# A change to a kernel

A Trainium2 kernel in raw Bass. Each change is traced through the code before it is run; then its result is given, and at the end why.

## The inputs

From the reference program:

~~~python
D_MODEL = 1024
BATCH = 1
SEQ = 1024
DEPTH = 2
DEC_BATCH = 1
DEC_SEQ = 32
PAST_LEN = 2048
CHUNK = 64
EPS = 1e-6
DH = 64
H_A = D_MODEL // (2 * DH)
A_W = H_A * DH
H_I = 8
D_I = 64
K_TOP = 256
QBLK = 64
N_BUCKETS = 32
T5_MAX_DIST = 1024
DK_B = 128
DV_B = 128
H_B = D_MODEL // (2 * DV_B)
B_KW = H_B * DK_B
B_VW = H_B * DV_B
H_C = D_MODEL // DH
C_W = H_C * DH
C_BACK = 8
C_WIN = C_BACK * CHUNK
REL_CLIP = 128
D_FF = ((-(-8 * D_MODEL // 3) + 255) // 256) * 256
N_EVEN = (DEPTH + 1) // 2
N_ODD = DEPTH // 2
EVEN_SIZES = (A_W, A_W, A_W, H_I * D_I, D_I, H_I, B_KW, B_KW, B_VW, B_VW)
EVEN_IN = sum(EVEN_SIZES)
kernel_name = "hybrid_streaming_dsa_hgrn2_chunkband"
F32 = jnp.float32
_drawn_inputs = setup_inputs
def setup_inputs(seed: int = 0) -> dict:
    key = jax.random.key(seed)
    ks = jax.random.split(key, 26)
    def nrm(k, shape, s):
        return jax.random.normal(k, shape, F32) * s
    c_buf = min(C_WIN, PAST_LEN)
    return {
        "x_prompt": nrm(ks[0], (BATCH, SEQ, D_MODEL), 1.0),
        "x_sample": nrm(ks[1], (DEC_BATCH, DEC_SEQ, D_MODEL), 1.0),
        "c_prompt": nrm(ks[2], (BATCH, D_MODEL), 1.0),
        "c_sample": nrm(ks[3], (DEC_BATCH, D_MODEL), 1.0),
        "cache_a_k": nrm(ks[4], (N_EVEN, DEC_BATCH, PAST_LEN, H_A, DH), 1.0),
        "cache_a_v": nrm(ks[5], (N_EVEN, DEC_BATCH, PAST_LEN, H_A, DH), 1.0),
        "cache_a_kidx": nrm(ks[6], (N_EVEN, DEC_BATCH, PAST_LEN, D_I), 1.0),
        "state_b": nrm(ks[7], (N_EVEN, DEC_BATCH, H_B, DK_B, DV_B), 0.5),
        "cache_c_k": nrm(ks[8], (N_ODD, DEC_BATCH, c_buf, H_C, DH), 1.0),
        "cache_c_v": nrm(ks[9], (N_ODD, DEC_BATCH, c_buf, H_C, DH), 1.0),
        "w_ada": nrm(ks[10], (DEPTH, D_MODEL, 6 * D_MODEL), 0.3 * D_MODEL ** -0.5),
        "b_ada": nrm(ks[11], (DEPTH, 6 * D_MODEL), 0.02),
        "norm_mix": 1.0 + nrm(ks[12], (DEPTH, D_MODEL), 0.05),
        "norm_ffn": 1.0 + nrm(ks[13], (DEPTH, D_MODEL), 0.05),
        "norm_final": 1.0 + nrm(ks[14], (D_MODEL,), 0.05),
        "w_in_even": nrm(ks[15], (N_EVEN, D_MODEL, EVEN_IN), D_MODEL ** -0.5),
        "w_out_even": nrm(ks[16], (N_EVEN, A_W + B_VW, D_MODEL), (A_W + B_VW) ** -0.5),
        "t5_table": nrm(ks[17], (N_BUCKETS, H_A), 0.5),
        "lb_logits": nrm(ks[18], (N_EVEN + 1, B_KW), 0.5),
        "norm_b_out": 1.0 + nrm(ks[19], (N_EVEN, B_VW), 0.05),
        "w_in_odd": nrm(ks[20], (N_ODD, D_MODEL, 3 * C_W), D_MODEL ** -0.5),
        "w_out_odd": nrm(ks[21], (N_ODD, C_W, D_MODEL), C_W ** -0.5),
        "rel_table_c": nrm(ks[22], (N_ODD, 2 * REL_CLIP + 1, H_C), 0.5),
        "w_ffn_gate": nrm(ks[23], (DEPTH, D_MODEL, D_FF), D_MODEL ** -0.5),
        "w_ffn_up": nrm(ks[24], (DEPTH, D_MODEL, D_FF), D_MODEL ** -0.5),
        "w_ffn_down": nrm(ks[25], (DEPTH, D_FF, D_MODEL), D_FF ** -0.5),
    }
def setup_inputs(seed=0):
    import zlib
    import numpy as np
    out = dict(_drawn_inputs(seed))
    spreads = {}
    factors = {'cache_a_k': 5.438,
     'cache_a_v': 4.295,
     'cache_a_kidx': 4.522,
     'cache_c_k': 5.286,
     'cache_c_v': 4.239,
     'norm_ffn': 4.753,
     't5_table': 8.0,
     'norm_b_out': 8.0,
     'rel_table_c': 7.034}
    for name, (base, spread) in spreads.items():
        noise = np.random.default_rng([zlib.crc32(name.encode()), seed]).standard_normal(out[name].shape)
        drawn = base * np.exp(spread * noise) if base else spread * noise
        out[name] = __import__('jax').numpy.asarray(drawn.astype(out[name].dtype))
    for name, factor in factors.items():
        out[name] = (out[name] * factor).astype(out[name].dtype)
    return out
~~~

## The kernel

This version passes the check below. Parts that the changes do not touch are left out, as marked.

~~~python
import math
from contextlib import ExitStack
import numpy as np
import concourse.bass as bass
from concourse import mybir
F32 = mybir.dt.float32
I32 = mybir.dt.int32
I16 = mybir.dt.int16
BF16 = mybir.dt.bfloat16
F32R = mybir.dt.float32r
ACT = mybir.ActivationFunctionType
ALU = mybir.AluOpType
AX_X = mybir.AxisListType.X
P = 128
D = 1024
KD = D // P
T = 1024
S = 32
N = T + S
PAST = 2048
EPS = 1e-6
DH = 64
# ... lines 23 to 29 left out
BACK = 8 * CHUNK
TILES = T // P
THIRD = N // 3
THIRDS = [(t * THIRD, (t + 1) * THIRD) for t in range(3)]
# ... lines 34 to 39 left out
Z1_CHUNKS = 16
T5_LEN = PAST + S - 1 + P
BAND_KEYS = BACK + P
# ... lines 43 to 48 left out
    def sb(self, name, shape, dt=F32):
        return self.stack.enter_context(self.nc.sbuf_tensor(name, shape, dt))
    def ps(self, name, shape, dt=F32):
        return self.stack.enter_context(self.nc.psum_tensor(name, shape, dt))
    def sem(self, name):
        self.sems.append(self.nc.alloc_semaphore(name))
        return self.sems[-1]
# ... lines 56 to 67 left out
        self.hi, self.lo = m.sb(f"{name}_hi", shape, F32R), m.sb(f"{name}_lo", shape, F32R)
    def rest(self, at):
        return self.hi[at].bitcast(F32)
def passes(pe, out, w_hi, w_lo, hi, lo, start, stop, onto=False):
    pe.matmul(out, w_hi, hi, start=start, stop=False, skip_group_check=onto)
    pe.matmul(out, w_hi, lo, start=False, stop=False, skip_group_check=onto)
    return pe.matmul(out, w_lo, hi, start=False, stop=stop, skip_group_check=onto)
# ... lines 75 to 82 left out
        last = passes(pe, out, *sides, start=k == 0, stop=k == len(blocks) - 1)
# ... lines 84 to 86 left out
ADA_FIRST = 2 * KD // ADA_GROUP
# ... lines 88 to 96 left out
TOK_TILES = [(lo, min(lo + P, N)) for lo in range(0, N, P)]
TOK_SAMPLES = len(TOK_TILES) - 1
TOK_ORDER = [TOK_SAMPLES] + list(range(TOK_SAMPLES))
BLOCK, HALF, KH = N // 4, N // 2, KD // 2
# ... lines 101 to 114 left out
RING, RING_WIDE = 6, 8
# ... lines 116 to 121 left out
        self.units = [("out", j, 0, KD) for j in range(KD // 2)] + [("up", f, 0, KD) for f in range(KF)]
        for first, nk in zip(PART_FIRST, TRUNK_PARTS):
# ... lines 124 to 131 left out
        self.split_no = {u: i for i, u in enumerate(self.split_units)}
# ... lines 133 to 178 left out
        self.bank, self.free_after, self.read_no, self.copy_no = {}, {}, {}, {}
# ... lines 180 to 217 left out
        self.place, self.before, held, narrow, wide = [], [], {}, 0, 0
# ... lines 219 to 237 left out
QUAD = 4 * KH * HALF
AHEAD = 6
class TrunkPlaces:
    def __init__(self, base, top):
        sums, kept, raw, ring = 2 * 4 * KH * P, 6 * 4 * HALF, 2 * 8 * KD * P, RING * 8 * KH * P
        after = base + 14 * QUAD
# ... lines 244 to 249 left out
class WeightsAhead:
    def __init__(self, m, io, l, places):
# ... lines 252 to 254 left out
        self.raw = [nc.alloc_sbuf_tensor_at(f"{name}_raw{b}", [P, 2 * KD * P], F32, offset=places.raw + 8 * KD * P * b) for b in range(2)]
        self.hi = nc.alloc_sbuf_tensor_at(f"{name}_ring_hi", [P, RING, KH * P], F32R, offset=places.ring)
        self.lo = nc.alloc_sbuf_tensor_at(f"{name}_ring_lo", [P, RING, KH * P], F32R, offset=places.ring + 4 * RING * KH * P)
# ... lines 258 to 261 left out
        self.w_in, self.w_hi, self.w_lo = [m.sem(f"{name}_in{b}") for b in range(2)], m.sem(f"{name}_hi"), m.sem(f"{name}_lo")
    def loads(self, sp):
        for u in range(2):
            for a in range(2):
                sp.dma_start(self.raw[u][:].rearrange("p (a k n) -> p a k n", a=2, k=KD)[:, a], self.w[2 * u + a]).then_inc(self.w_in[u], 16)
# ... lines 267 to 270 left out
    def split(self, pool, i):
        u, n = divmod(i, 4)
        own = self.raw[u][:, KH * P * n:KH * P * n + KH * P]
        pool.wait_ge(self.w_in[u], 32)
        pool.tensor_copy(self.hi[:, i], own).then_inc(self.w_hi, 1)
        pool.wait_ge(self.w_hi, i + 1)
# ... lines 277 to 283 stand in the diff
    gate_mix, gate_ffn = c.mod[:, l, 2], c.mod[:, l, 5]
    up_gain, up_shift = c.gains[:, 2 * l + 1], c.mod[:, l, 3]
    gain = c.norms[:, 4] if last else c.gains[:, 2]
    shift = None if last else c.mod[:, 1, 0]
    with Tools(nc) as m:
        name = f"tr{l}"
        base = nc.sbuf_base
        assert base + 14 * QUAD == min(places.raw, places.sums)
        SUM_AT, KEPT_AT = places.sums - base, places.kept - base
        m.sb(f"{name}_arena", [P, (places.end - base) // 4])
        def at(tile, shape, dt, offset):
            return nc.alloc_sbuf_tensor_at(f"{name}_{tile}", shape, dt, offset=base + offset)
# ... lines 296 to 298 left out
        homes = {M1: (8, 9), M2: (0, 1), B12: (4, 5), M3: (6, 7), M5: (4, 5), M6: (2, 3), M7: (10, 11), M4: (13, 12)}
# ... lines 300 to 313 left out
        value = [at(f"value{b}", [P, THIRD], F32, 8 * QUAD + 4 * THIRD * (3 + b)) for b in range(3)]
        wide_hi = at("wide_hi", [P, 2, KH * P], F32R, 9 * QUAD)
        wide_lo = at("wide_lo", [P, 2, KH * P], F32R, 9 * QUAD + 8 * KH * P)
        raw, ring_hi, ring_lo = early.raw, early.hi, early.lo
        w_sum = [at(f"w_sum{b}", [P, KH * P], F32, SUM_AT + 4 * KH * P * b) for b in range(2)]
        kept = [[at(f"kept{b}{i}", [P, 2, BLOCK], F32, KEPT_AT + 4 * HALF * (3 * b + i)) for i in range(3)] for b in range(2)]
# ... lines 320 to 322 left out
        pair_left, pair_right = [kept[0][0], kept[1][1]], [kept[0][1], kept[1][0]]
        pair_hi = [at(f"pair_hi{i}", [P, KH * P], F32R, o) for i, o in enumerate((KEPT_AT + 4 * HALF * 2, SUM_AT))]
        pair_lo = [at(f"pair_lo{i}", [P, KH * P], F32R, o) for i, o in enumerate((KEPT_AT + 4 * HALF * 5, SUM_AT + 4 * KH * P))]
        sq = [at(f"sq{b}", [P, THIRD], F32, KEPT_AT + 4 * THIRD * b) for b in range(2)]
# ... lines 327 to 333 stand in the diff
        pair = [m.ps(f"{name}_acc{b}", [P, 2, 512]) for b in range(4)]
        ring_pairs = [pair[1], pair[2], pair[0], pair[3]]
        gate_acc, up_acc = [pair[1], pair[0]], [pair[2], pair[3]]
# ... lines 337 to 339 left out
        src_in = [[m.sem(f"{name}_src_in{b}{half}") for half in range(2)] for b in range(4)]
# ... lines 341 to 354 left out
        left_done, right_done, left_stored, right_stored = (
            [m.sem(f"{name}_{s}{b}") for b in range(2)] for s in ("left", "right", "left_stored", "right_stored"))
# ... lines 357 to 365 left out
        copied = m.sem(f"{name}_copied")
# ... lines 367 to 369 left out
        ahead = next_pair(m, base + 11 * QUAD) if next_pair else None
        assert ahead is None or ahead.end <= base + 14 * QUAD
        block = m.block()
        def blocks_view(tile):
# ... lines 374 to 379 stand in the diff
                return ring_hi[:, n], ring_lo[:, n]
            if n < WIDE_PLACE:
                return pair_hi[n - PAIR_PLACE][:], pair_lo[n - PAIR_PLACE][:]
# ... lines 383 to 447 left out
        def place_free(eng, p, early=False):
# ... lines 449 to 498 left out
        def left_load(eng, p, q, kh):
            for k in range(2):
                f = PART_FIRST[p] + 2 * kh + k
                stored_inner(eng, f)
                dst = eighth_raw[p, q][:, k].rearrange("p (b n) -> p b n", b=2)
# ... lines 504 to 543 left out
        def _(sp):
            def weights(u):
                kind, j, first, nk = units[u]
# ... lines 547 to 551 left out
                for a in range(2):
                    if kind == "up":
                        src_w, dst = io["w_up" if a else "w_gate"][l][j], blocks_view(raw[b])[:, a]
                    elif kind == "down":
                        src_w, dst = io["w_down"][l][2 * j + a][:, first:first + nk, :], raw[b][:, raw_half(u, nk)[a]].rearrange("p (k n) -> p k n", k=nk)
                    elif kind == "tok":
                        half = slice(a * KD // 2, (a + 1) * KD // 2)
# ... lines 559 to 565 stand in the diff
                    samples_landed(sp)
                for half in range(2):
                    if (b, half) == (2 if l == 0 else 1, 1):
                        sp.wait_ge(mix_stored, 16)
                    sources(sp, b, half)
# ... lines 571 to 582 left out
            if ahead:
                for r in range(3):
                    sp.wait_ge(stored[r], 16 * 2 * 5)
# ... lines 586 to 595 left out
        def _(pool):
            def split(u, n, own):
                i = plan.slot_no[u, n]
                hi, lo = slot(u, n)
                width = own.shape[-1]
                if plan.by_act[i]:
                    pool.wait_ge(act_hi, plan.act_no[i] + 1)
                else:
                    slot_free(pool, i)
                    pool.tensor_copy(hi[:, 0:width], own).then_inc(w_hi, 1)
                    pool.wait_ge(w_hi, i + 1 - plan.act_no[i] - AHEAD)
                pool.tensor_tensor(lo[:, 0:width], own, hi[:, 0:width].bitcast(F32), ALU.subtract).then_inc(w_ready, 1)
            def combine(u):
# ... lines 609 to 616 left out
                pool.tensor_tensor(r21, r11, r21, ALU.subtract).then_inc(combined, 1)
                pool.wait_ge(combined, 4 * f + 2)
                pool.tensor_tensor(r11, w_sum[b][:], r11, ALU.subtract).then_inc(combined, 1)
                pool.wait_ge(combined, 4 * f + 3)
                split(u, 2, r11)
                pool.tensor_tensor(r12, r12, r11, ALU.subtract).then_inc(combined, 1)
# ... lines 623 to 678 left out
            for i in range(plan.slot_no[DOWN_FIRST, 0], len(plan.slots)):
                u, n = plan.slots[i]
                kind, j, first, nk = units[u]
# ... lines 682 to 712 left out
        def _(pe):
# ... lines 714 to 837 left out
            def matmuls(u, t):
                kind, j, first, nk = units[u]
# ... lines 840 to 925 left out
        def _(act):
# ... lines 927 to 1069 left out
            def squares(u, t):
                kind, j, first, nk = units[u]
# ... lines 1072 to 1083 left out
            def outputs(u, t, copies):
                kind, j, first, nk = units[u]
# ... lines 1086 to 1091 left out
                if kind == "tok":
                    lo, hi = TOK_TILES[t]
                    r = copies % 3
                    if copies >= 3:
                        act.wait_ge(stored[r], 16 * (copies // 3))
                    act.activation(value[r][0:hi - lo, 0:TOK_WIDE], pair[s % 3][0:hi - lo, side, 0:TOK_WIDE], ACT.Copy
                                   ).then_inc(copied, 1)
                    act.wait_ge(copied, n + 1)
                    act.dma_start(io["zt1"][lo:hi, TOK_WIDE * j:TOK_WIDE * (j + 1)], value[r][0:hi - lo, 0:TOK_WIDE]
                                  ).then_inc(stored[r], 16)
                    return copies + 1
                lo, hi = THIRDS[t]
                for a in range(2):
                    r = (copies + a) % 3
                    if copies + a >= 3:
                        act.wait_ge(stored[r], 16 * ((copies + a) // 3))
                    done = act.activation(value[r][:], pair[s % 3][:, a, 0:THIRD], ACT.Copy)
                done.then_inc(copied, 1)
# ... lines 1110 to 1117 stand in the diff
                if j == 0:
                    act.wait_ge(h_ready, 3 * KD)
                else:
                    act.wait_ge(folded, j)
                act.activation(tmp[0][:, 0:TOK_WIDE], pair[s % 3][:, 0, 0:TOK_WIDE], ACT.Copy).then_inc(parts_copied, 1)
            def roots(t):
                act.wait_ge(ssq_ready, t + 1)
                act.activation(token_root[:, t, :], pair[3][:, t % 2, THIRD:THIRD + 3], ACT.Sqrt, bias=eps[:, 0:1], scale=1.0 / D
# ... lines 1126 to 1206 left out
                cast(f, 6)
            store_inner(KF - 1)
            act.activation(root_first[:], eps[:], ACT.Sqrt)
# ... lines 1210 to 1222 stand in the diff
                elif what == "parts":
                    copy_parts(u)
                elif what == "sum":
# ... lines 1226 to 1228 left out
            assert copies == (0 if last else Z1_STORES)
        @block.vector
        def _(dve):
# ... lines 1232 to 1263 left out
            def lower(product, k):
# ... lines 1265 to 1275 left out
                dve.tensor_tensor(quad[product][1][:, k], source[product][:, k], quad[product][0][:, k].bitcast(F32),
                                  ALU.subtract).then_inc(quad_ready, 1)
            def pair_product(f, right):
                dve.wait_ge(pair_done, pair_no(2 * right + 1, f, 1))
                dve.wait_ge(pair_gate[f], right + 1)
# ... lines 1281 to 1298 left out
            def sum_u4(f):
# ... lines 1300 to 1306 left out
                first, right, up = values_of(f)[0:3]
# ... lines 1308 to 1319 left out
            def sum_gate_right(f):
                b, n = f % 2, f // 2
                right = values_of(f)[1]
# ... lines 1323 to 1331 left out
            def right_product(f):
                b, n = f % 2, f // 2
                _, right, up = values_of(f)[0:3]
# ... lines 1335 to 1337 left out
            def left_product(f):
                b, n = f % 2, f // 2
                first, left = values_of(f)[0], values_of(f)[3]
# ... lines 1341 to 1398 left out
            def residual(u, t):
                kind, j, first, nk = units[u]
# ... lines 1401 to 1503 left out
            for k in range(KH // 2, KH):
                dve.wait_ge(shifted, 2 * KH + k + 1)
                dve.tensor_tensor(full[0][:, k], full[1][:, k], full[0][:, k], ALU.subtract).then_inc(combo_upper, 1)
            for k in range(KH // 2, KH):
                dve.wait_ge(shifted, 3 * KH + k + 1)
                first_difference(dve, k)
                dve.tensor_tensor(full[1][:, k], full[3][:, k], full[1][:, k], ALU.subtract).then_inc(combo_upper, 1)
            for k in range(KH // 2, KH):
                dve.wait_ge(combo_upper, k + 1)
                dve.tensor_tensor(full[3][:, k], full[3][:, k], full[0][:, k], ALU.subtract).then_inc(combo_upper, 1)
# ... lines 1514 to 1516 left out
            for k in range(KH):
                differences(dve, k)
                dve.wait_ge(shifted, KH + k + 1)
                dve.tensor_tensor(full[2][:, k], full[2][:, k], full[3][:, k], ALU.subtract).then_inc(combo4, 1)
# ... lines 1521 to 1527 left out
            for f in range(2, KF):
# ... lines 1529 to 1540 left out
                if f == KF - 1:
                    for k in range(2, TRUNK_PARTS[0]):
                        for h in range(2):
                            part_rest(0, k, h)
# ... lines 1545 to 1554 stand in the diff
                    rests_after(u, t)
                elif what == "norm":
                    norm(t)
                elif what == "inverse":
# ... lines 1559 to 1561 left out
def shifted(skew, rows, length, shift, keys):
# ... lines 1563 to 1566 left out
SAMPLE_KEYS = PAST + S
SAMPLE_AT = score_offset(TILES)
def choosing(m, score, mask_sample_dram, room, regrouped):
    rows = [(P, score_offset(i), P * (i + 1)) for i in range(2, TILES)] + [(S, SAMPLE_AT, SAMPLE_KEYS)]
    R = len(rows)
    least, flip, trial, keep = (m.sb(f"choose_{x}", [P, R], I32) for x in ("least", "flip", "trial", "keep"))
# ... lines 1573 to 1575 left out
    half = SAMPLE_KEYS // 2
# ... lines 1577 to 1580 left out
    masked, stored, cleared = m.sem("mask_ready"), m.sem("mask_stored"), m.sem("choose_cleared")
    def count_rows(dve, r, compare, bound):
        for j, (p, at, width) in enumerate(rows):
# ... lines 1584 to 1591 left out
    def choose(dve):
# ... lines 1593 to 1613 left out
        dve.tensor_tensor(trial[:], least[:], flip[:], ALU.bitwise_xor).then_inc(ready, 1)
# ... lines 1615 to 1618 left out
        for j, (p, at, width) in enumerate(rows):
# ... lines 1620 to 1644 left out
Z1_STORES = 3 * Z1_CHUNKS + 4 * len(TOK_TILES)
# ... lines 1646 to 1652 left out
        units = [("z", p) for p in pairs]
        self.units = units[:7] + [("tok", 2), ("tok", 3)] + units[7:] + [("tok", 0), ("tok", 1)]
        self.steps = [(u, "z", a, t) for t in range(3) for u in range(2) for a in range(2)]
        for u, (kind, what) in enumerate(self.units):
# ... lines 1657 to 1686 left out
        u, kind, a, t = self.steps[s]
        return self.units[u][1][a] if kind == "z" else None
def front_phase(nc, io, moving, low_at, score, c, next_pair, stored):
    plan = FrontPlan()
    units, steps = plan.units, plan.steps
    with Tools(nc) as m:
        raw_at = nc.sbuf_base
        raw = [m.sb(f"f_raw{b}", [P, 2 * KD * P]) for b in range(2)]
# ... lines 1695 to 1709 left out
        dots = [m.ps(f"f_dots{b}", [P, 2, 512]) for b in range(2)]
        ada_acc = m.ps("f_ada_acc", [P, 512])
        w_in = [m.sem(f"f_w_in{b}") for b in range(2)]
        w_ready, step_done, copied, w_piece = (m.sem(f"f_{x}") for x in ("w_ready", "step", "copied", "w_piece"))
# ... lines 1714 to 1719 left out
            m.sem(f"f_ada_{x}") for x in ("half", "copied", "turned", "added"))
# ... lines 1721 to 1755 left out
        def blocks_view(tile):
            return tile[:].rearrange("p (a k n) -> p a k n", a=2, k=KD)
# ... lines 1758 to 1760 left out
        def _(sp):
            def weights(u):
# ... lines 1763 to 1774 left out
                for a, chunk in enumerate(what):
                    dst = blocks_view(raw[b])[:, a]
# ... lines 1777 to 1781 left out
            def ada_weights(n):
                g, half = divmod(n, 2)
# ... lines 1784 to 1811 left out
            halves = 2 * ADA_FIRST
# ... lines 1813 to 1882 left out
        def _(pe):
            def index_unit(n):
# ... lines 1885 to 1893 left out
                if src == "past":
                    for hd in range(2):
                        half = slice(DH * hd, DH * hd + DH)
# ... lines 1897 to 1901 left out
                for hd in range(2):
                    half = slice(DH * hd, DH * hd + DH)
                    keys = ki_low if hd else ki
# ... lines 1905 to 1907 left out
            def ada_item(what, g):
# ... lines 1909 to 1919 left out
                half = int(what == "half1")
# ... lines 1921 to 2271 left out
        self.keys, self.blocks = past + S, past // P
        self.tail = past >= 1024
        self.pieces = [(lo, lo + 1024) for lo in range(0, past, 1024)] if self.tail else [(0, self.keys)]
        self.after = after
        self.quads = [(lo, min(lo + 4, self.blocks)) for lo in range(0, self.blocks, 4)]
class FirstPair:
    def __init__(self, m, name, z, q0, k0, skew, width, at):
        nc = m.nc
        self.at, self.end = at, at + 8 * width + 8 * T
        self.bias = nc.alloc_sbuf_tensor_at(f"{name}_bias0", [P, 2, width], F32, offset=at)
        self.q, self.k = (nc.alloc_sbuf_tensor_at(f"{name}_{x}0", [P, T], F32, offset=at + 8 * width + 4 * T * n)
                          for n, x in enumerate("qk"))
        self.sources = (z[q0][:, 0:T], z[k0][:, 0:T], shifted(skew[0:2], P, width + P - 1, P - 1, width))
        self.landed = m.sem(f"{name}_first")
    def loads(self, sp):
        q, k, bias = self.sources
        sp.dma_start(self.bias[:], bias).then_inc(self.landed, 16)
        sp.dma_start(self.q[:], q).then_inc(self.landed, 16)
        sp.dma_start(self.k[:], k).then_inc(self.landed, 16)
# ... lines 2291 to 2297 stand in the diff
    U = len(units)
    G = heads // 4
    blocks = [keys[i] // P for _, i in units]
    quads = side.quads + [(side.blocks, side.blocks + 1)]
    joined = mask is None
    depth = 4 if joined else 3
# ... lines 2304 to 2312 left out
    def tile(s):
        return item(s)[1] if item(s)[0] == "tile" else None
# ... lines 2315 to 2360 left out
        held[place] = n
    act_no = [sum(by_act[:n]) for n in range(len(by_act) + 1)]
    last_turn = [turn_no[s, turns_of(s) - 1] for s in range(last_of)]
    with Tools(nc) as m:
# ... lines 2365 to 2376 stand in the diff
        extra = [extra_all[:, a, :] for a in range(4)] if mask is not None else None
        prob_all = sb(f"{name}_prob", [P, 2 * depth * max(keys)])
        prob = [prob_all[:, max(keys) * a:max(keys) * a + max(keys)] for a in range(2 * depth)]
        spread = [sb(f"{name}_spread{b}", [P, 4 * P]) for b in range(2)] if mask is not None else None
        probT = [sb(f"{name}_probT{a}", [P, 2 * max(keys)]) for a in range(2)]
        least, total, inv = (sb(f"{name}_{x}", [P, 2 * U]) for x in ("least", "sum", "inv"))
        if out_at is None:
            oT = [sb(f"{name}_oT{b}", [P, T]) for b in range(2)]
        else:
            oT = [nc.alloc_sbuf_tensor_at(f"{name}_oT{b}", [P, T], F32, offset=out_at + 4 * T * b) for b in range(2)]
        dots = [m.ps(f"{name}_dots{a}", [P, 1024]) for a in range(2)]
        turn = [m.ps(f"{name}_turn{b}", [P, 512]) for b in range(2)]
# ... lines 2389 to 2395 stand in the diff
        s_mask = sb(f"{name}_s_prob", [P, side.keys]) if mask is not None else None
        s_tail = sb(f"{name}_s_tail", [S, P])
        s_least, s_total, s_inv = sb(f"{name}_s_least", [P, G, 4]), sb(f"{name}_s_sum", [P, G]), sb(f"{name}_s_inv", [P, G])
        s_o = [sb(f"{name}_s_o{b}", [P, DH]) for b in range(2)]
        s_oT = [sb(f"{name}_s_oT{b}", [DH, P]) for b in range(2)]
        s_small_in = m.sem(f"{name}_s_small_in")
        s_k_in, s_v_in, s_bias_in = ([m.sem(f"{name}_s_{x}{g}") for g in range(G)] for x in ("k_in", "v_in", "bias_in"))
        s_mask_in, s_zero, s_masked = m.sem(f"{name}_s_mask_in"), m.sem(f"{name}_s_zero"), m.sem(f"{name}_s_masked")
        s_top, s_prob_ready, s_inv_ready = (m.sem(f"{name}_s_{x}") for x in ("top", "prob", "inv"))
        qk_in, bias_in, v_in, stored = ([m.sem(f"{name}_{x}{b}") for b in range(2)] for x in ("qk_in", "bias_in", "v_in", "stored"))
        head = early(m, io) if early else None
        ahead = next_weights(m) if next_weights else None
        band_masked, extra_ready, dots_done, logits = (m.sem(f"{name}_{x}") for x in ("band", "extra", "dots", "logits"))
# ... lines 2409 to 2416 left out
        def z_landed(eng):
            for r in range(3):
                eng.wait_ge(z_stored[r], 16 * ((z_stores - r + 2) // 3))
# ... lines 2420 to 2429 left out
        def logits_of(u, hd):
            return sums_before[step_of["tile", u]] + hd + 1
        def prob_of(s, hd):
# ... lines 2433 to 2438 stand in the diff
        def _(sp):
            def loads(g):
# ... lines 2441 to 2447 stand in the diff
                    sp.wait_ge(logits, logits_of(TILES * (g - 1) - 1, 1))
                if g:
                    sp.dma_start(bias[b][:], shifted(skew[2 * g:2 * g + 2], P, width + P - 1, P - 1, width)).then_inc(bias_in[b], 16)
# ... lines 2451 to 2454 left out
            def side_loads(g):
                own = g % own_sides
                if g >= own_sides:
                    sp.wait_ge(dots_done, dots_after[step_of["side", g - own_sides]])
                sp.dma_start(s_k[own][:], side.k_past[2 * g:2 * g + 2].rearrange("c p n -> p c n")).then_inc(s_k_in[g], 16)
                if g >= own_sides:
                    sp.wait_ge(turned, value_no[g - own_sides] + 1)
                sp.dma_start(s_v[own][:], side.v_past[:, 256 * g:256 * g + 256].rearrange("(i p) n -> p i n", p=P)
                             ).then_inc(s_v_in[g], 16)
            def side_small_loads():
                for hd in range(2):
                    half = slice(DH * hd, DH * hd + DH)
                    sp.dma_start(s_q[half, :, hd::2, :].rearrange("p g c n -> p (g c) n"),
                                 z[q0:q0 + 2 * G, half, T:N].rearrange("c p n -> p c n")).then_inc(s_small_in, 16)
                sp.dma_start(s_k_new[:], z[k0:k0 + 2 * G, :, T:N].rearrange("c p n -> p c n")).then_inc(s_small_in, 16)
                sp.dma_start(s_v_new[:], vt[T:N, v0:v0 + 256 * G]).then_inc(s_small_in, 16)
# ... lines 2471 to 2486 left out
            for g in range(pairs):
# ... lines 2488 to 2494 left out
                if g < pairs - 1:
                    sp.wait_ge(finished, 2 * (g + 1))
                    sp.dma_start(mix[g][:, 0:T], oT[g % 2][:]).then_inc(stored[g % 2], 16)
# ... lines 2498 to 2500 left out
            for half in range(2):
                sp.wait_ge(finished, 2 * pairs - 1 + half)
                own = slice(T // 2 * half, T // 2 * half + T // 2)
                sp.dma_start(mix[pairs - 1][:, own], oT[1][:, own]).then_inc(last_stored if half else stored[1], 16)
                if half == 0:
                    for b in range(2):
                        sp.wait_ge(stored[b], 16 * (pairs // 2))
# ... lines 2508 to 2514 left out
        def _(pool):
            for hd in range(2):
                pool.memset(s_q[DH * (1 - hd):DH * (2 - hd), :, hd::2, :], 0.0).then_inc(s_zero, 1)
                pool.wait_ge(s_zero, hd + 1)
            def side_mask(piece):
                g, part = divmod(piece, 4)
# ... lines 2521 to 2525 left out
            def mask_band(g):
# ... lines 2527 to 2529 left out
                pool.memset(bias[b][0:CHUNK, :, width - CHUNK:width], MASKED).then_inc(band_masked, 1)
# ... lines 2531 to 2547 left out
            else:
                for u, (g, i) in enumerate(units):
# ... lines 2550 to 2552 left out
                    for hd in range(2):
                        if u >= 2:
                            pool.wait_ge(logits, logits_of(u - 2, hd))
# ... lines 2556 to 2561 left out
        def at_dots(s):
            return 512 * (s % 2) if not wide(s) else 0
        def dots_free(pe, s):
            if s and (wide(s) or wide(s - 1)):
                pe.wait_ge(logits, sums_before[s])
            elif s >= 2:
# ... lines 2568 to 2580 stand in the diff
                    for hd in range(2):
                        half = slice(DH * hd, DH * hd + DH)
                        last = pe.matmul(dots[hd][:, at_dots(s) + lo:at_dots(s) + hi], q[b][half, P * i:P * i + P],
                                         k[b][half, first + lo:first + hi], start=True, stop=True)
                last.then_inc(dots_done, 1)
            def turns(s, j):
# ... lines 2587 to 2593 left out
                pe.wait_ge(prob_ready if mask is not None else weighed, 2 * u + (1 if cols.stop <= keys[i] else 2))
# ... lines 2595 to 2617 left out
            def spread_inverse(quad):
# ... lines 2619 to 2621 left out
                for j in range(4):
                    for hd in range(2):
                        col = 2 * (4 * quad + j) + hd
# ... lines 2625 to 2658 left out
            def side_values(s):
# ... lines 2660 to 2663 left out
                for c in range(side.blocks + 1):
                    for j in range(4):
                        of_head = slice(DH * j, DH * j + DH)
                        if c < side.blocks:
                            left = probT[s % 2][:, P * c + S * j:P * c + S * j + S]
                            right = s_v[g % own_sides][:, c, of_head]
                        else:
                            left = s_tail[:, S * j:S * j + S]
                            right = s_v_new[:, 256 * g + DH * j:256 * g + DH * j + DH]
                        last = pe.matmul(turn_at(n)[S * j:S * j + S, 0:DH], left, right, start=c == 0, stop=c == side.blocks)
                last.then_inc(turned, 1)
            def side_turn_out(g):
                n = side_out_no[g]
                wait_copies(pe, max(turn_before[n], value_no[g]) + 1)
                pe.transpose(turn_at(n)[0:DH, 0:P], s_o[g % 2][:], ident[:]).then_inc(turned, 1)
# ... lines 2679 to 2698 left out
        def _(dve):
            def logit(s, hd):
                u = tile(s)
                g, i = units[u]
                n, b = keys[i], g % 2
                dve.wait_ge(dots_done, dots_after[s])
# ... lines 2705 to 2707 left out
                else:
                    dve.wait_ge(band_masked, 2 * g + 2)
                    add = bias[b][:, hd, width - n:width]
# ... lines 2711 to 2716 stand in the diff
                if group(s) is not None:
                    side_copy(s, j)
                    return
# ... lines 2720 to 2727 left out
            def finish(quad):
                g, part = divmod(quad, 2)
                b = g % 2
                dve.wait_ge(out_done, 4 * quad + 4)
                if part == 0 and g >= 2:
                    dve.wait_ge(stored[b], 16 * (g // 2))
                if mask is None:
                    dve.tensor_copy(oT[b][:, 512 * part:512 * part + 512], out[quad % 2][:]).then_inc(finished, 1)
# ... lines 2736 to 2739 left out
            def side_logit(s, p):
                g = group(s)
                lo, hi = side.pieces[p]
                if p == 0:
                    if mask is not None:
                        dve.wait_ge(s_masked, 4 * G)
# ... lines 2746 to 2751 left out
                dve.wait_ge(dots_done, dots_after[s] - len(side.pieces) + p + 1)
                dve.tensor_tensor_reduce(side_prob(g)[:, lo:hi], dots[p][:, 0:hi - lo], s_bias[g][:, lo:hi], -DH ** -0.5,
                                         3.0e38, ALU.add, ALU.min, s_least[:, g, p:p + 1]).then_inc(logits, 1)
            def side_tail(g):
                n = tail_no[g]
                dve.wait_ge(turned, n + 1)
                dve.tensor_tensor_reduce(side_prob(g)[:, side.keys - S:side.keys], turn_at(n)[:, 0:S], s_bias[g][:, side.keys - S:side.keys],
                                         -DH ** -0.5, 3.0e38, ALU.add, ALU.min, s_least[:, g, 2:3]).then_inc(dve_copied, 1)
            def side_top(s):
                g = group(s)
                parts = len(side.pieces) + side.tail
                dve.wait_ge(logits, sums_before[s + 1])
# ... lines 2764 to 2831 left out
        def _(act):
            def exp(s, hd):
                u = tile(s)
                n, col = keys[units[u][1]], 2 * u + hd
# ... lines 2836 to 2909 left out
ROUND = 3 * P
# ... lines 2911 to 2913 left out
        at, self.io, self.c = nc.sbuf_base, io, c
# ... lines 2915 to 2967 left out
        for hd in range(HB):
# ... lines 2969 to 2990 left out
        for side, first, own, landed in ((self.f, FB, self.f_in, None), (self.q, QB, self.q_in, self.f_in[1])):
# ... lines 2992 to 3007 left out
def recurrence(nc, io, c, head, mix, next_weights, samples_stored, tiles_stored, tail_stored):
# ... lines 3009 to 3011 left out
    with Tools(nc) as m:
        own = RecurrenceInputs(m)
# ... lines 3014 to 3038 left out
        stored = m.sem("hg_stored")
        ahead = next_weights(m)
        block = m.block()
        def part(tile, n, pr):
# ... lines 3043 to 3058 left out
        def tiles_at(n, at, offset):
            j, left = divmod(at - offset, 4)
# ... lines 3061 to 3228 left out
        def _(act):
            def fill(tile, value):
                shape = tile.shape
# ... lines 3232 to 3243 left out
            def silus(n):
                width = min(ROUND, N - ROUND * n)
                act.wait_ge(own.q_in[n - 1], 16)
                act.activation(q[n][:, :, 0:width], q[n][:, :, 0:width], ACT.Silu).then_inc(q_done, 1)
            for n in range(1, ROUNDS):
                width = min(ROUND, N - ROUND * n)
# ... lines 3250 to 3476 left out
        self.ident = m.sb("ident", [P, P])
        self.ones = m.sb("ones", [P, P])
        self.fold = m.sb("fold", [P, S])
def build_program(nc, io):
    def dram(name, shape):
        io[name] = nc.dram_tensor(f"scratch_{name}", shape, F32, kind="Internal").ap()
    dram("skew_a", [HA, P * SKEW_A])
    dram("skew_s", [HA, S * SKEW_S])
    dram("skew_c", [HC, P * SKEW_C])
    dram("mask_s", [S, SAMPLE_KEYS])
    dram("t5_line", [HA, T5_LEN])
    dram("rel_line", [HC, BAND_LEN])
# ... lines 3489 to 3494 stand in the diff
        firsts = []
# ... lines 3496 to 3501 stand in the diff
            return firsts[-1]
        def recurrence_head(tools, tensors):
            heads.append(RecurrenceHead(tools, tensors, c, score_at))
            return heads[0]
        score_at = nc.sbuf_base
        with Tools(nc) as s:
            score = s.sb("score", [P, SAMPLE_AT + SAMPLE_KEYS])
            with Tools(nc) as f:
                low_at = nc.sbuf_base + 4 * KD * N
                front_phase(nc, io, Halves(f, "h00", [P, KD, N]), low_at, score, c, lambda tools, at: first_pair(
                    tools, "pa", io["z0"], QA, KA, io["skew_a"], T, at), z0_stored)
            attention_phase(nc, "pa", io, io["z0"], QA, KA, io["zt0"], 0, io["skew_a"], T, HA, None, score,
                            SampleSide(io["ka_past"], io["va_past"], PAST, io["skew_s"], SKEW_S, S - 1, io["mask_s"], [15, 31]),
                            c.ident, io["mix0"], firsts[-1], samples_stored[0], tiles_stored[0], z0_stored, Z0_STORES, early=recurrence_head)
        places = [TrunkPlaces(nc.sbuf_base + 4 * KD * N, top) for top in (False, True)]
        early = []
        def weights_ahead(tools, l):
            early.append(WeightsAhead(tools, io, l, places[l]))
            return early[-1]
# ... lines 3521 to 3530 stand in the diff
def wide_blocks_of(w, n):
    return w.reshape(KD, P, n, 512).transpose(2, 1, 0, 3)
def features(a):
    return np.ascontiguousarray(a.T.reshape(KD, P, -1).transpose(1, 0, 2))
def arrays_of(i):
    i = {k: np.asarray(v) for k, v in i.items()}
    w = i["w_in_even"][0]
    qa, ka, va, qi, ki, wi, qb, fb, ib, gb = np.split(w, np.cumsum([512, 512, 512, 512, 64, 8, 512, 512, 512]), axis=1)
# ... lines 3539 to 3541 left out
    w1 = i["w_in_odd"][0]
# ... lines 3543 to 3588 left out
    arrays, io = {}, {}
    for name, a in arrays_of(inputs).items():
        arrays[f"in_{name}_dram"] = a = np.ascontiguousarray(a)
        io[name] = nc.dram_tensor(f"in_{name}_dram", a.shape, mybir.dt.from_np(a.dtype), kind="ExternalInput").ap()
    for name, shape in _OUTS:
        io[name] = nc.dram_tensor(f"out_{name}_dram", shape, F32, kind="ExternalOutput").ap()
# ... lines 3595 to 3611 left out
~~~

## The check

Each version is built for the chip and then run in the instruction-level simulator with its race detector on. The run must end, and the outputs must be finite and agree with the reference within bounds. A version can fail by a data race, a semaphore race, a deadlock, NaN or inf, wrong values, a read of memory that it has not written, or a refusal by the build. The simulator fills memory that was never written with NaN and refuses most reads of bytes that still belong to an earlier tile.

## Change 1, to the kernel above

~~~diff
--- before.py
+++ after.py
@@ -277,7 +277,9 @@
         pool.tensor_tensor(self.lo[:, i], own, self.hi[:, i].bitcast(F32), ALU.subtract).then_inc(self.w_lo, 1)
     def done(self, pool):
         pool.wait_ge(self.w_lo, AHEAD)
-def trunk_phase(nc, io, l, x, c, places, early, mix_stored, next_pair=None, samples_stored=None, stored=None):
+PLAIN_PAIRS = 2
+Z1_SPLITS = 3 * (Z1_CHUNKS // 2 - PLAIN_PAIRS)
+def trunk_phase(nc, io, l, x, c, places, early, mix_stored, next_pair=None, samples_stored=None, stored=None, split_stored=None):
     last = l == 1
     plan = TrunkPlan(last)
     units, events = plan.units, plan.events
@@ -327,7 +329,9 @@
         total = [at(f"total{t}", [P, THIRD], F32, KEPT_AT + 4 * THIRD * (2 + t)) for t in range(3)]
         if last:
             sq += [at(f"sq{b}", [P, THIRD], F32, KEPT_AT + 4 * THIRD * (3 + b)) for b in (2, 3)]
-        token_root = at("token_root", [P, 3, 3], F32, KEPT_AT + 4 * THIRD * 7)
+        token_root = at("token_root", [P, 3, 3], F32, KEPT_AT + 4 * THIRD * 8)
+        split = [at(f"split{b}", [P, 4, THIRD], F32R, KEPT_AT + 4 * THIRD * 4 * b) for b in range(2)]
+        split_hi, split_lo = m.sem(f"{name}_split_hi"), m.sem(f"{name}_split_lo")
         late_adds = max(plan.add_no.values()) - 1
         eps = m.sb(f"{name}_eps", [P, 1])
         root_first = m.sb(f"{name}_root_first", [P, 1])
@@ -374,6 +378,9 @@
             return tile[:].rearrange("p (a k n) -> p a k n", a=2, k=KD)
         def wide_view(tile):
             return tile[:].rearrange("p (k n) -> p k n", k=KD)
+        def split_no(u, t):
+            kind, j, first, nk = units[u]
+            return 3 * (j - PLAIN_PAIRS) + t if kind == "z" and j >= PLAIN_PAIRS else None
         def slot(u, i):
             n = plan.place[plan.slot_no[u, i]]
             if n < RING:
@@ -559,7 +566,7 @@
                         to, of = divmod(TOK_WIDE * j, 512)
                         src_w, dst = io["wt1"][to][:, half, of:of + TOK_WIDE], wide_view(raw[b])[:, half, :]
                     else:
-                        src_w, dst = (io["w_out"][l] if kind == "out" else io["w1"])[2 * j + a], blocks_view(raw[b])[:, a]
+                        src_w, dst = io["w_out"][l][2 * j + a] if kind == "out" else io["w1"][j + Z1_CHUNKS // 2 * a], blocks_view(raw[b])[:, a]
                     sp.dma_start(dst, src_w).then_inc(w_in[u % 4], 16)
             for b in range(1, 4):
                 if b == 3 and samples_stored:
@@ -1110,8 +1117,12 @@
                 act.wait_ge(copied, n + 1)
                 for a in range(2):
                     r = (copies + a) % 3
-                    act.dma_start(io["z1"][2 * j + a][:, lo:hi], value[r][:]).then_inc(stored[r], 16)
+                    act.dma_start(io["z1"][j + Z1_CHUNKS // 2 * a][:, lo:hi], value[r][:]).then_inc(stored[r], 16)
                 return copies + 2
+            def split_store(n):
+                act.wait_ge(split_lo, 2 * n + 2)
+                lo, hi = THIRDS[n % 3]
+                act.dma_start(io["z1_split"][n // 3][:, :, lo:hi], split[n % 2][:].bitcast(F32)).then_inc(split_stored[n % 2], 16)
             def copy_parts(u):
                 s, j = plan.step[u, TOK_SAMPLES], units[u][1]
                 act.wait_ge(step_done, s + 1)
@@ -1210,13 +1221,17 @@
             for b in range(2):
                 act.wait_ge(left_stored[b], 16 * (KF // 2))
                 act.wait_ge(right_stored[b], 16 * (KF // 2))
+            to_store = None
             for what, u, t in events:
                 if what == "end":
                     kind = units[u][0]
                     if u in plan.squared:
                         squares(u, t)
                     elif kind in ("z", "tok"):
+                        if to_store is not None:
+                            split_store(to_store)
                         copies = outputs(u, t, copies)
+                        to_store = split_no(u, t)
                     uppers_after(u, t)
                 elif what == "read":
                     uppers_after(u, t)
@@ -1545,10 +1560,22 @@
                 right_product(f)
                 sum_up_left(f)
                 left_product(f)
+            def split_values(u, t, n):
+                own = split[n % 2]
+                dve.wait_ge(copied, plan.copy_no[u, t])
+                if n >= 2:
+                    dve.wait_ge(split_stored[n % 2], 16 * (n // 2))
+                for a in range(2):
+                    whole = value[(2 * (3 * units[u][1] + t) + a) % 3]
+                    dve.tensor_copy(own[:, a], whole[:]).then_inc(split_hi, 1)
+                    dve.wait_ge(split_hi, 2 * n + a + 1)
+                    dve.tensor_tensor(own[:, 2 + a], whole[:], own[:, a].bitcast(F32), ALU.subtract).then_inc(split_lo, 1)
             for what, u, t in events:
                 if what == "end":
                     if units[u][0] == "down":
                         residual(u, t)
+                    if split_no(u, t) is not None:
+                        split_values(u, t, split_no(u, t))
                     rests_after(u, t)
                 elif what == "read":
                     seventh_residual(u, t)
@@ -2291,7 +2318,7 @@
     def done(self, sp):
         sp.wait_ge(self.landed, 48)
 def attention_phase(nc, name, io, z, q0, k0, vt, v0, skew, width, heads, back, mask, side, ident, mix, first, s_stored, last_stored,
-                    z_stored, z_stores, out_at=None, early=None, next_weights=None):
+                    z_stored, z_stores, out_at=None, early=None, next_weights=None, split=None, split_stored=None):
     pairs = heads // 2
     keys = [P * min(i + 1, (back or TILES) + 1) for i in range(TILES)]
     units = [(g, i) for g in range(pairs) for i in range(TILES)]
@@ -2365,12 +2392,20 @@
         places = [(first.at, first.end)]
         if out_at is not None:
             places.append((out_at, out_at + 8 * T))
-        def sb(tile, shape):
+        def sb(tile, shape, dt=F32):
             for n, (at, end) in enumerate(sorted(places)):
                 if nc.sbuf_base <= at < nc.sbuf_base + 4 * math.prod(shape[1:]):
                     m.sb(f"{name}_kept_free{n}", [P, (end - nc.sbuf_base) // 4])
-            return m.sb(tile, shape)
+            homes_of[tile] = nc.sbuf_base
+            return m.sb(tile, shape, dt)
+        homes_of = {}
         q, k = [first.q, sb(f"{name}_q1", [P, T])], [first.k, sb(f"{name}_k1", [P, T])]
+        raw_homes = [homes_of[f"{name}_{x}1"] for x in "qk"]
+        if joined:
+            q_hi, k_hi = ([sb(f"{name}_{x}_hi{b}", [P, T], F32R) for b in range(2)] for x in "qk")
+            homes = [(first.at + 8 * width, first.at + 8 * width + 4 * T), raw_homes]
+            q_lo, k_lo = ([nc.alloc_sbuf_tensor_at(f"{name}_{x}_lo{b}", [P, T], F32R, offset=homes[b][n]) for b in range(2)]
+                          for n, x in enumerate("qk"))
         v = [sb(f"{name}_v{b}", [P, TILES, P]) for b in range(2)]
         bias = [first.bias, sb(f"{name}_bias1", [P, 2, width])]
         extra_all = sb(f"{name}_extra", [P, 4, T]) if mask is not None else None
@@ -2389,7 +2424,7 @@
         out = [m.ps(f"{name}_out{b}", [P, 512]) for b in range(2)]
         s_q = sb(f"{name}_s_q", [P, G, 4, S])
         s_k_new, s_v_new = sb(f"{name}_s_k_new", [P, 2 * G, S]), sb(f"{name}_s_v_new", [S, 256 * G])
-        own_sides = G - 1 if joined else 1
+        own_sides = 1
         s_k = [sb(f"{name}_s_k{g}", [P, 2, side.past]) for g in range(own_sides)]
         s_v = [sb(f"{name}_s_v{g}", [P, side.blocks, 256]) for g in range(own_sides)]
         s_bias = [sb(f"{name}_s_bias{g}", [P, side.keys]) for g in range(G)]
@@ -2433,6 +2468,13 @@
             return prob[2 * (s % depth) + hd]
         def side_prob(g):
             return s_mask[:] if mask is not None else prob_of(step_of["side", g], 0)[:, 0:side.keys]
+        def in_parts(g):
+            return joined and g >= PLAIN_PAIRS
+        def in_halves(s):
+            g, i = units[tile(s)]
+            return in_parts(g) and keys[i] == 640
+        def halves(ap, n):
+            return ap.rearrange("p (b n) -> p b n", n=n)[:, :, 0:320]
         def group_columns(u, j):
             return slice(512 * j, min(512 * j + 512, 2 * keys[units[u][1]]))
         @block.sync
@@ -2441,7 +2483,13 @@
                 b = g % 2
                 if g >= 2:
                     sp.wait_ge(dots_done, dots_after[step_of["tile", TILES * (g - 1) - 1]])
-                if g:
+                if in_parts(g):
+                    if g == PLAIN_PAIRS:
+                        for landed in split_stored:
+                            sp.wait_ge(landed, 16 * Z1_SPLITS // 2)
+                    for n, part in enumerate((q_hi, k_hi, q_lo, k_lo)):
+                        sp.dma_start(part[b][:].bitcast(F32), split[g - PLAIN_PAIRS][:, n, 0:T]).then_inc(qk_in[b], 16)
+                elif g:
                     sp.dma_start(q[b][:], z[q0 + g][:, 0:T]).then_inc(qk_in[b], 16)
                     sp.dma_start(k[b][:], z[k0 + g][:, 0:T]).then_inc(qk_in[b], 16)
                 if g >= 2:
@@ -2568,13 +2616,34 @@
                 pe.wait_ge(logits, sums_before[s - 1])
         @block.tensor
         def _(pe):
+            def split_scores(s):
+                u = tile(s)
+                g, i = units[u]
+                b, n = g % 2, keys[i]
+                first = P * (i + 1) - n
+                wide_by = 320 if in_halves(s) else max(n, 256)
+                for piece in range(2 if in_halves(s) else 1):
+                    for p, (left, right) in enumerate(((q_hi, k_hi), (q_hi, k_lo), (q_lo, k_hi))):
+                        for hd in range(2):
+                            half = slice(DH * hd, DH * hd + DH)
+                            at = at_dots(s) + 512 * piece
+                            last = pe.matmul(dots[hd][:, at:at + wide_by], left[b][half, P * i:P * i + P],
+                                             right[b][half, first + wide_by * piece:first + wide_by * piece + wide_by],
+                                             start=p == 0, stop=p == 2)
+                last.then_inc(dots_done, 1)
             def scores(s):
                 u = tile(s)
                 g, i = units[u]
                 b, n = g % 2, keys[i]
                 if i == 0 and g:
-                    pe.wait_ge(qk_in[b], 32 * ((g + 1) // 2))
+                    if joined:
+                        pe.wait_ge(qk_in[b], 64 * (g // 2) + 32 * b)
+                    else:
+                        pe.wait_ge(qk_in[b], 32 * ((g + 1) // 2))
                 dots_free(pe, s)
+                if in_parts(g):
+                    split_scores(s)
+                    return
                 first = P * (i + 1) - n
                 for lo in range(0, n, 512):
                     hi = min(lo + 512, n)
@@ -2711,6 +2780,10 @@
                 if s >= depth:
                     dve.wait_ge(turned, last_turn[s - depth] + 1)
                 col = 2 * u + hd
+                if in_halves(s):
+                    dve.tensor_tensor_reduce(halves(prob_of(s, hd)[:, 0:n], 320), halves(dots[hd][:], 512), halves(add, 320), -DH ** -0.5,
+                                             3.0e38, ALU.add, ALU.min, least[:, col:col + 1]).then_inc(logits, 1)
+                    return
                 dve.tensor_tensor_reduce(prob_of(s, hd)[:, 0:n], dots[hd][:, at_dots(s):at_dots(s) + n], add, -DH ** -0.5,
                                          3.0e38, ALU.add, ALU.min, least[:, col:col + 1]).then_inc(logits, 1)
             def copy(s, j):
@@ -3489,6 +3562,7 @@
     dram("mix0", [KD, P, N])
     dram("mix1", [KD, P, N])
     dram("inner", [KF, P, N])
+    io["z1_split"] = nc.dram_tensor("scratch_z1_split", [Z1_CHUNKS // 2 - PLAIN_PAIRS, P, 4, N], F32, kind="Internal").ap()
     with Tools(nc) as m:
         c = Constants(m)
         heads = []
@@ -3496,6 +3570,7 @@
         samples_stored = [[m.sem(f"{name}_s_stored{b}") for b in range(2)] for name in ("pa", "pc")]
         tiles_stored = [m.sem(f"{name}_last_stored") for name in ("pa", "pc")]
         tail_stored = m.sem("hg_last_stored")
+        split_stored = [m.sem(f"z1_split_stored{b}") for b in range(2)]
         z0_stored, z1_stored = ([m.sem(f"{z}_stored{r}") for r in range(3)] for z in ("z0", "z1"))
         def first_pair(*of):
             firsts.append(FirstPair(*of))
@@ -3521,10 +3596,11 @@
         recurrence(nc, io, c, heads[0], io["mix0"], lambda tools: weights_ahead(tools, 0), samples_stored[0], tiles_stored[0], tail_stored)
         x = m.sb("x", [P, KD, N])
         trunk_phase(nc, io, 0, x, c, places[0], early[0], tail_stored, lambda tools, at: first_pair(
-            tools, "pc", io["z1"], 0, 8, io["skew_c"], BAND_KEYS, at), stored=z1_stored)
+            tools, "pc", io["z1"], 0, 8, io["skew_c"], BAND_KEYS, at), stored=z1_stored, split_stored=split_stored)
         attention_phase(nc, "pc", io, io["z1"], 0, 8, io["zt1"], 0, io["skew_c"], BAND_KEYS, HC, 4, None,
                         SampleSide(io["kc_past"], io["vc_past"], BACK, io["skew_c"], SKEW_C, P - 1, None, [15, 31, 47, 63]),
-                        c.ident, io["mix1"], firsts[-1], samples_stored[1], tiles_stored[1], z1_stored, Z1_STORES, nc.sbuf_base + 8 * QUAD, next_weights=lambda tools: weights_ahead(tools, 1))
+                        c.ident, io["mix1"], firsts[-1], samples_stored[1], tiles_stored[1], z1_stored, Z1_STORES, nc.sbuf_base + 8 * QUAD, next_weights=lambda tools: weights_ahead(tools, 1),
+                        split=io["z1_split"], split_stored=split_stored)
         trunk_phase(nc, io, 1, x, c, places[1], early[-1], tiles_stored[1], samples_stored=samples_stored[1])
 def blocks_of(w, k):
     return np.ascontiguousarray(w.reshape(k, P, -1, P).transpose(2, 1, 0, 3))
~~~

### Trace

1. The hunks, in order.
- Constants: `PLAIN_PAIRS = 2`, `Z1_SPLITS = 3 * (8 - 2) = 18`; `trunk_phase` gains `split_stored`.
- `token_root` moves from KEPT_AT+4·THIRD·7 to ·8. Two new tiles `split[b]`, [P,4,352] F32R, sit at KEPT_AT+4·THIRD·4·b. New semaphores `split_hi`, `split_lo`.
- `split_no(u,t)`: 3(j−2)+t for z units with j≥2.
- z weights and the `z1` store use chunk j+8a instead of 2j+a.
- `split_store` on ACT: DMA of `split[n%2]` to `z1_split`, incrementing `split_stored`; it is issued one event late through `to_store`.
- `split_values` on DVE: reads `value[r]`, writes `split`.
- Attention: `q_hi`, `k_hi` new; `q_lo`, `k_lo` alias the raw q/k homes; `own_sides = 1`.
- `in_parts`, `in_halves`, `halves`; four loads per pair on `qk_in[b]`; `split_scores` on PE into `dots`; a new `qk_in` wait; a strided logit reduce.
- DRAM `z1_split` [6,P,4,N], the semaphores, the call arguments.

2. Placement. THIRD = 352, so a unit of 4·THIRD is 1408 B. `kept` = 6·4·528 = 12672 B = 9 units. `split[0]` covers units 0–3, `split[1]` units 4–7. `token_root` at unit 8 takes 36 B and fits inside the ninth. `split` aliases `sq` (units 0,1), `total` (2–4) and the `kept` tiles. In layer 0 the z units consume the normed h, so the last users of `sq` and `total` belong to the norm. The lines that order those users against the first split write (the waits in `squares`, `norm` and the PE ssq matmuls) are left out, so this stays unjudged. The move of `token_root` onto the tail of `kept[1][2]` is likewise decided by lines left out.

3. Chunk mapping. Unit j now computes chunks j and j+8, and both weight load and store use `j + Z1_CHUNKS // 2 * a`. With q0=0 and k0=8, a=0 is q of pair j and a=1 is k of pair j. `split` holds (q_hi, k_hi, q_lo, k_lo) at indices 0..3, which matches `enumerate((q_hi, k_hi, q_lo, k_lo))`. `split[g - PLAIN_PAIRS]` matches `n // 3` = j−2. FirstPair needs chunks 0 and 8; both now come from unit 0, stored first, so the `16 * 2 * 5` wait covers no less than before.

4. Which `value` slot DVE reads. `outputs` uses r = (copies+a)%3. If z units start at copies = 0 and run in j,t order, copies = 2(3j+t), which equals the index in `split_values`. The unit order is left out; Z1_STORES = 48+36 fits either order, and 36 tok stores first would leave the index mod 3 unchanged.

5. Read after write on `value`. DVE waits `copied >= plan.copy_no[u, t]`. ACT waits `copied >= n + 1`, with n defined on a line left out, so whether `copy_no` equals n+1 cannot be read. Unjudged.

6. Write after read on `value`: does ACT overwrite a slot that DVE still reads? Event j=2,t=0 (n=0): copies=12, slots 0 (a=0) and 1 (a=1). DVE reads slot 0 twice, then slot 1 twice, ending with `split_lo` = 2. The next z event, copies=14, writes slots 2 and 0. Before it ACT runs `split_store(to_store)` with `act.wait_ge(split_lo, 2 * n + 2)` = 2, which covers both subtractions, and each follows its copy through the `split_hi` wait. Middle, n=7: wait 16, reached after the eighth call. Last, n=17: the store comes at the next z or tok end event, wait 36. The wait stands ahead of `outputs`, so the overwrite is ordered. If no tok end event followed the last z event the final store would be missing; the event order is left out, and `copy_parts` suggests tok units follow.

7. Reuse of `split`. n=2 writes `split[0]` after `split_stored[0] >= 16`, the store of n=0. ACT issues that store at event 1, before the copy that DVE waits for at n=2; no cycle arises. One DMA per semaphore is in flight at a time, because store n+2 needs `split_lo` from DVE, which waited for store n. Totals: 9 stores × 16 = 144 per semaphore; the attention wait is `16 * Z1_SPLITS // 2` = 288//2 = 144. They agree. Layer 1 has no z units as far as `copies == 0` shows.

8. `qk_in` counts for pc (8 pairs). b=1: g=1 adds 32, g=3 reaches 96, g=5 160, g=7 224. The wait 64(g//2)+32b gives 32, 96, 160, 224. b=0: g=2 64, g=4 128, g=6 192; the wait gives the same. Each is the full count of all DMAs issued, since loads for g≥2 wait `dots_done` of pair g−2's last tile. That same wait frees the aliased homes: `q_lo[0]` overlies `first.q`, last read by g=0's matmuls, and `q_lo[1]` overlies q1, last read in g=1. DMA writes the lo tiles under their new names before PE reads them.

9. DMA dtype. The Trainium skill, DMA: Bandwidth & Descriptors, says a float32r destination always casts and a cast is SWDGE only. Both new DMAs bitcast to F32 on the SBUF side, so they are plain copies on SP/ACT. Whether the build refuses an F32R matmul operand written through an F32 view, the Trainium skill does not say.

10. `split_scores`. keys = 128, 256, 384, 512, 640×4. i=0: first=0, wide_by=256, reads k columns 0..255, all loaded; the reduce reads only n=128. i=3: 512 columns, one bank. i=7: first=384, pieces 384..704 and 704..1024, written at `at_dots(s)` = 0 (if `wide`) and 512. The reduce reads `halves(dots, 512)[:, :, 0:320]`, the same columns, against prob and bias split into 2×320. Each head has its own `dots[hd]` tensor, so the interleaved groups of the two row tiles use different banks, and each group's `start=p == 0` clears only its own bank. The Trainium skill, PSUM — Partial Sum Buffer, warns of two row tiles in one bank; that does not occur. The increment on the last matmul is sound since matmuls complete in program order. One `dots_done` increment per tile is kept.

11. `own_sides = 1` with G=4. `side_loads(g)` for g≥1 waits `dots_done` and `turned` of group g−1, the path pa already takes with G=2. A deadlock needs SP to block there before loads that PE needs earlier; the issue order (2471–2494) is left out. Previously only g=3 waited, on group 0. With `after` = [15,31,47,63] the groups are 16 tiles apart; a risk remains that groups 1 and 2 are issued up front, where SP would wait on side 0's dots ahead of pair loads.

12. Space in pc: +4×4096 B for the hi tiles, −2×(4096+4096) B for `s_k`, `s_v`. Net zero; padding around `places` cannot be summed. `homes_of` is read after the padding, so it holds the true base.

13. Precision: hi·hi + hi·lo + lo·hi is the scheme of `passes`; only lo·lo is dropped.

14. Weighing. No printed line yields a certain fault. The riskiest new access that can be traced is DVE's read of `value` against ACT's next copy, closed by `act.wait_ge(split_lo, 2 * n + 2)`. Open items include, in the order the check would meet them: a build refusal on the F32R operands, a race of `split` with `sq`/`total` users, a deadlock in the side loads. The last two rest on unseen lines, the first on what the Trainium skill does not say. The forecast is a pass, with moderate confidence.

Verdict before the run: it passes the check (chance of passing: 56 in 100).

### Result

The version passed the check. It also gave the right result on a Trainium2 chip.

## Why change 1 passed

A near version was refused by the build:

~~~text
ValueError: only gpsimd can initiate dmas that cast (dtypes that differ, or float32r to float32r), but attempted to cast in_=AP(tensor=SBTensorHandle(name='tr0_split0_11458', shape=VecI64([128, 4, 352]), dtype=dt.float32r, base_partition=0, manual_sbuf_range=(216416, 222048), manual_base_name='tr0_split0', donated_from=None), offset=0, ap=[[1408, 128], [352, 4], [1, 352]], const_val=None, runtime_checks=(), dep_tracking_offset=None) to out=AP(tensor=DRamTensorHandle(name='scratch_z1_split', shape=VecI64([6, 128, 4, 1056]), dtype=dt.float32r, base_partition=0, manual_sbuf_range=None, manual_base_name=None, donated_from=None), offset=0, ap=[[4224, 128], [1056, 4], [1, 352]], const_val=None, ru [cut]
~~~

From that version to this one (the hunks that bear on the fault; 2 others are left out):

~~~diff
--- before.py
+++ after.py
@@ -1123,5 +1123,5 @@
                 act.wait_ge(split_lo, 2 * n + 2)
                 lo, hi = THIRDS[n % 3]
-                act.dma_start(io["z1_split"][n // 3][:, :, lo:hi], split[n % 2][:]).then_inc(split_stored, 16)
+                act.dma_start(io["z1_split"][n // 3][:, :, lo:hi], split[n % 2][:].bitcast(F32)).then_inc(split_stored[n % 2], 16)
             def copy_parts(u):
                 s, j = plan.step[u, TOK_SAMPLES], units[u][1]
@@ -2486,7 +2486,8 @@
                 if in_parts(g):
                     if g == PLAIN_PAIRS:
-                        sp.wait_ge(split_stored, 16 * Z1_SPLITS)
+                        for landed in split_stored:
+                            sp.wait_ge(landed, 16 * Z1_SPLITS // 2)
                     for n, part in enumerate((q_hi, k_hi, q_lo, k_lo)):
-                        sp.dma_start(part[b][:], split[g - PLAIN_PAIRS][:, n, 0:T]).then_inc(qk_in[b], 16)
+                        sp.dma_start(part[b][:].bitcast(F32), split[g - PLAIN_PAIRS][:, n, 0:T]).then_inc(qk_in[b], 16)
                 elif g:
                     sp.dma_start(q[b][:], z[q0 + g][:, 0:T]).then_inc(qk_in[b], 16)
@@ -3562,5 +3563,5 @@
     dram("mix1", [KD, P, N])
     dram("inner", [KF, P, N])
-    io["z1_split"] = nc.dram_tensor("scratch_z1_split", [Z1_CHUNKS // 2 - PLAIN_PAIRS, P, 4, N], F32R, kind="Internal").ap()
+    io["z1_split"] = nc.dram_tensor("scratch_z1_split", [Z1_CHUNKS // 2 - PLAIN_PAIRS, P, 4, N], F32, kind="Internal").ap()
     with Tools(nc) as m:
         c = Constants(m)
~~~

The near version was refused over the dtype of the first of the two new DMA paths. `split[b]`, `q_hi`, `k_hi`, `q_lo` and `k_lo` are F32R tiles, stored from ACT and loaded from SP.

The rule comes from the message: only gpsimd may issue a DMA that casts, and float32r to float32r counts as a cast. The Trainium skill, DMA: Bandwidth & Descriptors, agrees: a float32r destination always casts, and casts are SWDGE only.

The near version declared `z1_split` as F32R and passed `split[n % 2][:]` unchanged. The message names that pair, `tr0_split0` [128, 4, 352] into `scratch_z1_split` [6, 128, 4, 1056], both float32r, which is the store in `split_store`. This version declares the scratch `F32` and uses `split[n % 2][:].bitcast(F32)`, so both sides are float32 and the DMA is a plain copy. `part[b][:].bitcast(F32)` does the same for the four loads on SP; without it the destination would be float32r and likely meet the same refusal (not run).

On ordering, `act.wait_ge(split_lo, 2 * n + 2)` stands before `outputs` and keeps ACT from overwriting a `value` slot that DVE still reads. The final waits match: 9 stores × 16 = 144 per semaphore.

The trace in hindsight. Step 9 decided it: it named the cast rule and found the F32 views on both DMA paths, though it did not state that the DRAM scratch being F32 is part of the fix. Steps 2, 4, 5, 6 (the last store), 7 (layer 1), 10 (`wide`) and 11 rested on left-out lines. The pass settles them for the check: no race of `split` with `sq`/`total` users, no deadlock with `own_sides = 1`, the final `split_store` is issued, the space fits, and the build accepts these F32R matmul operands, which DMAs from the Internal scratch `z1_split` write through an F32 view. The chip run gave right values as well.

To carry over. When a change sends an F32R tile through DRAM with DMAs issued from SP or ACT, check that the destination of each DMA is not float32r: an F32 scratch tensor and a `.bitcast(F32)` view on the SBUF side keep it a plain copy.
